# A change to a kernel

A Trainium2 kernel in raw Bass for eight cores. Each change is traced through the code before it is run; then its result is given, and at the end why.

## The inputs

From the reference program:

~~~python
D_MODEL = 1024
BATCH = 1
SEQ = 1024
DEPTH = 1
SSM_EXPAND = 2
SSM_D_INNER = SSM_EXPAND * D_MODEL
SSM_HEAD_DIM = 64
SSM_HEADS = SSM_D_INNER // SSM_HEAD_DIM
SSM_GROUPS = 8
SSM_STATE = 128
SSM_CONV = 4
SSM_CHUNK = 256
SSM_XBC = SSM_D_INNER + 2 * SSM_GROUPS * SSM_STATE
SC_WIDTH = D_MODEL
SC_CONV = 3
D_IN_PROJ = SSM_D_INNER + SSM_XBC + SSM_HEADS + 4 * SC_WIDTH
SPLIT_Z = SSM_D_INNER
SPLIT_XBC = SPLIT_Z + SSM_XBC
SPLIT_DT = SPLIT_XBC + SSM_HEADS
SPLIT_SCB = SPLIT_DT + SC_WIDTH
SPLIT_SCC = SPLIT_SCB + SC_WIDTH
SPLIT_SCX = SPLIT_SCC + SC_WIDTH
N_BRANCH = 2
DN_ALPHA = (2 * DEPTH) ** 0.25
DN_BETA = (8 * DEPTH) ** -0.25
LN_EPS = 1e-5
RMS_EPS = 1e-5
DT_MIN = 1e-3
DT_MAX = 1e-1
kernel_name = "hybrid_ssd_shortconv_gated_merge"
_drawn_inputs = setup_inputs
def setup_inputs(seed: int = 0) -> dict:
    key = jax.random.key(seed)
    ks = jax.random.split(key, 20)
    f32 = jnp.float32
    nrm = lambda k, shape, sc: jax.random.normal(k, shape, f32) * sc
    u_dt = jax.random.uniform(ks[7], (DEPTH, SSM_HEADS), f32)
    dt0 = jnp.exp(u_dt * (math.log(DT_MAX) - math.log(DT_MIN)) + math.log(DT_MIN))
    dt_bias = dt0 + jnp.log(-jnp.expm1(-dt0))
    return {
        "x": nrm(ks[0], (BATCH, SEQ, D_MODEL), 1.0),
        "c": nrm(ks[1], (BATCH, D_MODEL), 1.0),
        "w_mod": nrm(ks[2], (DEPTH, D_MODEL, 3 * D_MODEL), 0.5 * D_MODEL ** -0.5),
        "b_mod": nrm(ks[3], (DEPTH, 3 * D_MODEL), 0.01),
        "w_in": nrm(ks[4], (DEPTH, D_MODEL, D_IN_PROJ), D_MODEL ** -0.5),
        "conv_ssm_w": nrm(ks[5], (DEPTH, SSM_CONV, SSM_XBC), SSM_CONV ** -0.5),
        "conv_ssm_b": nrm(ks[6], (DEPTH, SSM_XBC), 0.01),
        "dt_bias": dt_bias,
        "a_log": jnp.log(jax.random.uniform(ks[8], (DEPTH, SSM_HEADS), f32, 1.0, 16.0)),
        "d_skip": 1.0 + nrm(ks[9], (DEPTH, SSM_HEADS), 0.1),
        "ssm_norm_w": 1.0 + nrm(ks[10], (DEPTH, SSM_D_INNER), 0.1),
        "conv_sc_w": nrm(ks[11], (DEPTH, SC_CONV, SC_WIDTH), SC_CONV ** -0.5),
        "w_branch_a": nrm(ks[12], (DEPTH, SSM_D_INNER, D_MODEL), DN_BETA * SSM_D_INNER ** -0.5),
        "w_branch_b": nrm(ks[13], (DEPTH, SC_WIDTH, D_MODEL), DN_BETA * SC_WIDTH ** -0.5),
        "w_gate": nrm(ks[14], (DEPTH, D_MODEL, N_BRANCH * D_MODEL), D_MODEL ** -0.5),
        "b_gate": nrm(ks[15], (DEPTH, N_BRANCH * D_MODEL), 0.01),
        "w_out": nrm(ks[16], (DEPTH, D_MODEL, D_MODEL), DN_BETA * D_MODEL ** -0.5),
        "ln_g": 1.0 + nrm(ks[17], (DEPTH, D_MODEL), 0.1),
        "ln_b": nrm(ks[18], (DEPTH, D_MODEL), 0.01),
    }
def setup_inputs(seed=0):
    import zlib
    import numpy as np
    out = dict(_drawn_inputs(seed))
    spreads = {}
    factors = {'b_mod': 8.0,
     'conv_ssm_b': 8.0,
     'd_skip': 8.0,
     'ssm_norm_w': 6.386,
     'b_gate': 30.065,
     'ln_b': 5.848}
    for name, (base, spread) in spreads.items():
        noise = np.random.default_rng([zlib.crc32(name.encode()), seed]).standard_normal(out[name].shape)
        drawn = base * np.exp(spread * noise) if base else spread * noise
        out[name] = __import__('jax').numpy.asarray(drawn.astype(out[name].dtype))
    for name, factor in factors.items():
        out[name] = (out[name] * factor).astype(out[name].dtype)
    return out
~~~

## The kernel

This version passes the check below. Parts that the changes do not touch are left out, as marked.

~~~python
import numpy as np
import concourse.bass as bass
from concourse import mybir
F32 = mybir.dt.float32
F32R = mybir.dt.float32r
ALU = mybir.AluOpType
ACT = mybir.ActivationFunctionType
N_CORES = 8
P = 128
SEQ = 1024
D = 1024
KT = D // P
CH = SEQ // P
OWN = SEQ - P
HALF = 512
INNER = 2 * D
GROUPS = 8
GW = INNER // GROUPS
HEADS = 32
HPG = HEADS // GROUPS
HD = INNER // HEADS
HALO = 4
WIN = P + HALO
LN_EPS = 1e-5
RMS_EPS = 1e-5
ALPHA = 2.0 ** 0.25
X_COL = INNER
B_COL = X_COL + INNER
C_COL = B_COL + GROUPS * P
DT_COL = C_COL + GROUPS * P
SCB_COL = DT_COL + HEADS
SCC_COL = SCB_COL + D
SCX_COL = SCC_COL + D
SCG_COL = SCX_COL + D
CONV_W = 0
CONV_B = CONV_W + 4 * 32
SC_W = CONV_B + 32
B_MOD = SC_W + 3 * 8
NORM_W = B_MOD + 16
C_VEC = NORM_W + 16
MASK = C_VEC + 8
N_PAR = MASK + CH
R_DTB, R_ALOG, R_DSKIP, R_GATE = 0, HEADS, 2 * HEADS, 3 * HEADS
R_MOD = R_GATE + 2 * D
R_LNG = R_MOD + D
R_LNB = R_LNG + D
R_C = R_LNB + D
N_ROWS = R_C + D
RAW, RING = 3, 5
TAIL_RAW = 4
AHEAD = RING - 1
CV = 2
X_BY_SCALAR = 6
MOD_RING = 2
WIN_RING = 3
LO_PARTS = 2
LO_COLS = HALF // LO_PARTS
def schedule():
# ... lines 59 to 65 left out
        21: ([("WA", 10), ("C", 7)], [("SCX", 7), ("WA", 11)]), 22: ([], [("GT", 1)]),
    }
    gate_mods = {5: (0,), 7: (1,), 8: (2,), 10: (3,), 11: (4,), 13: (5,), 14: (6,), 16: (7,), 17: (8,)}
    between = {16: [("qT", 0)], 19: [("gate", 0)], 22: [("qT", 1)]}
    jobs = [("first", 0), ("lo", ("P", 2, 0)), ("tap", 0), ("tap", 1),
            ("conv", 0), ("dt", 0), ("conv", 1), ("P", 2), ("dtT", 0), ("Q", 2), ("T", 0),
            ("tap", 2), ("C", 0), ("decay", 0), ("SCC", 0), ("hi", ("P", 3, 0)),
            ("conv", 2), ("Z", 0), ("T", 1), ("SCX", 0)]
    for i in range(3, 3 * GROUPS - 1):
        g, r = divmod(i, 3)
        jobs += [("P", i)] + (between.get(i, []) if r else [("A", g - 1)]) + [("Q", i), ("T", i - 1), ("tap", i)]
        jobs += own[i][0] + [("conv", i)] + own[i][1]
        jobs += [("mod", m) for m in gate_mods.get(i, ())] + [(("state", "y", "yT")[r], g - 1)]
        jobs += [("rms", g - 1)] if r == 2 else []
    i, g = 3 * GROUPS - 1, GROUPS - 1
    jobs += [("P", i), ("rms", g - 1), ("yT", g - 1), ("Q", i), ("tap", i), ("conv", i), ("hi", ("WA", 2 * g - 1, 0)),
             ("T", i - 1), ("WA", 2 * g - 2), ("GT", 0), ("T", i), ("A", g), ("WA", 2 * g - 1),
             ("state", g), ("WB", 0), ("y", g), ("WB", 1), ("yT", g), ("WB", 2), ("rms", g), ("WA", 2 * g), ("mix", 0),
             ("WB", 3), ("mT", 0), ("WA", 2 * g + 1), ("mix", 1), ("WO", 0), ("mT", 1), ("WO", 2), ("WO", 1), ("WO", 3)]
    return jobs
WINDOWS = ("C", "SCC", "SCX")
N_UNITS = {"first": 2, "P": 1, "Z": 4, "SG": 4, "SB": 4, "GT": 4,
           "WB": 2, "WA": 1, "WO": 2}
WHOLE = ("WB", "WO")
N_TFILLS = {"dt": 2, "dtT": 1, "decay": 1, "T": 2, "A": 1, "state": 1, "y": 1, "yT": 1, "qT": 1, "mT": 1, "gate": 2}
N_OFILLS = {"C": 1, "SCC": 1, "SCX": 1, "Z": 1, "SG": 1, "SB": 1, "GT": 1, "WB": 1, "WA": 1, "WO": 1}
def numbered():
    unit, tfill, ofill = {}, {}, {}
    n = t = o = 0
    for job in schedule():
        unit[job], tfill[job], ofill[job] = n, t, o
        n += N_UNITS.get(job[0], 0)
        t += N_TFILLS.get(job[0], 0)
        if job[0] in ("WB", "WO") and job[1] % 2:
            ofill[job] = ofill[(job[0], job[1] - 1)]
        else:
            o += N_OFILLS.get(job[0], 0)
    return unit, tfill, ofill, n
def tile_kind(i):
    return divmod(i, 3)
def conv_tile(i):
    g, r = tile_kind(i)
    return 16 + g if r == 0 else 2 * g + r - 1
def build(nc, x, par_in, rows_in, w_mod, w_mod_gate, w_dt, w_units, w_windows, out):
    jobs = schedule()
    unit, tfill, ofill, n_units = numbered()
    vector_units = [unit[(i[0], i[1])] + i[2] for kind, i in jobs if kind == "lo"]
    whole_units = [unit[job] + k for job in jobs if job[0] in WHOLE for k in range(N_UNITS[job[0]])]
    def lo_by_vector(n):
        return n in vector_units
    def slot_before(n):
        return max(m for m in range(n % RING, n, RING) if m not in whole_units)
    def split_count(n):
        return sum(m not in whole_units for m in range(n + 1))
    def lo_value(n):
        return sum(lo_by_vector(m) == lo_by_vector(n) and m not in whole_units for m in range(n + 1))
    top = [1152]
    def place(name, shape, dt=F32, at=None):
        size = (4 * int(np.prod(shape[1:])) + 31) // 32 * 32
        where = top[0] if at is None else at
        if at is None:
            top[0] += size
        return nc.alloc_sbuf_tensor_at(name, shape, dt, offset=where)
# ... lines 129 to 148 left out
    acc_g = place("acc_g", [P, D], at=xt_at + 24576)
# ... lines 150 to 187 left out
    dt_m = place("dt_m", [P, CH, HEADS])
    a_t = place("a_t", [P, CH, HEADS], at=small_at + 9 * 1024)
    a_hi = place("a_hi", [P, HEADS], F32R)
    a_lo = place("a_lo", [P, HEADS])
    wdec = place("wdec", [P, CH, HEADS])
    dec_in = place("dec_in", [P, HEADS])
    shift = place("shift", [P, KT])
    scale1 = place("scale1", [P, KT])
    stats = place("stats", [P, 2, 2, 6])
    mv = place("mv", [P, CH, 2])
    rstd = place("rstd", [P, CH])
    shift_x = place("shift_x", [P, CH], at=xw_at + 7424)
    sq = place("sq", [P, GROUPS])
    y_rstd = place("y_rstd", [P, GROUPS])
    eps = place("eps", [P, 2])
    stats_e, mv_e, rstd_e = stats[:, 0, :, :], mv[:, 0, :], rstd[:, 0:1]
    assert top[0] <= nc.sbuf_usable_end, (top[0], nc.sbuf_usable_end)
    raw_tail = place("raw_tail", [P, 2 * TAIL_RAW, 1024], at=u_at + 32 * 1024)
    mx = place("mx", [P, D], at=u_at)
    m_f = place("m_f", [P, KT, P], at=u_at + 4096)
    res = place("res", [P, D], at=u_at + 12288)
    ob = place("ob", [P, D], at=u_at + 16384)
    mb = place("mb", [P, D], at=u_at + 24576)
    x_own = place("x_own", [P, D], at=u_at + 8192)
    lng_b = place("lng_b", [P, D], at=u_at + 20480)
    lnb_b = place("lnb_b", [P, D], at=u_at + 28672)
    pair = [nc.alloc_psum_tensor(f"pair{k}", [P, SEQ], F32) for k in range(2)]
    tbs = nc.alloc_psum_tensor("tbs", [P, SEQ], F32)
    tb = [tbs[:, HALF * k:HALF * (k + 1)] for k in range(2)]
    ows = nc.alloc_psum_tensor("ows", [P, SEQ], F32)
    ow = [ows[:, HALF * k:HALF * (k + 1)] for k in range(2)]
    S = nc.alloc_semaphore
    consts = S("consts")
    par_in_s, heads_in, wdt_in = S("par_in"), S("heads_in"), S("wdt_in")
    x_in = [S(f"x_in{k}") for k in range(CH)]
    mod_in = [S(f"mod_in{k}") for k in range(MOD_RING)]
    raw_in = [S(f"raw_in{k}") for k in range(RAW + TAIL_RAW)]
    win_in, win_used = [S(f"win_in{k}") for k in range(WIN_RING)], S("windows_multiplied")
    uwin_s, uwin_ready = S("u_window_copied"), S("u_window_masked")
    hi_done, lo_pool, lo_vec = S("hi_done"), S("lo_by_pool"), S("lo_by_vector")
    wdt_hi_s, wdt_lo_s = S("wdt_hi_done"), S("wdt_lo_done")
    used = S("units_multiplied")
    t_filled, t_free = S("t_filled"), [S("t_free0"), S("t_free1")]
    o_free = [S("o_free0"), S("o_free1")]
    ln_s, var_s, root_s, rstd_s = S("ln_steps"), S("variance_and_eps"), S("inverse_root"), S("rstd_ready")
    xn_act, xn_vec, xn_pool = S("x_normed_act"), S("x_normed_vec"), S("x_normed_pool")
    sc_in, c_in, c_bank_s = [S(f"w_sc_in{k}") for k in range(KT)], S("c_row_in"), S("c_broadcast")
    mod_ready, gate_s, b1_s = S("mod_ready"), S("gate_steps"), S("scale_bias_plus_one")
    x_filled, uf_s, uhi_s, ulo_s, um_s = S("x_filled"), S("u_written"), S("u_hi"), S("u_lo"), S("u_masked")
    ulo_vec, um_vec = S("u_lo_by_vector"), S("u_masked_by_vector")
    tap_s, conv_s, silu_s = S("first_tap"), S("taps_added"), S("tile_ready")
    dt_sum_s, dts, dta, exp_a_s = S("dt_parts_added"), S("dt_steps"), S("dt_act_steps"), S("exp_a_ready")
    bo_s = S("b_own_copied")
    c_s, c_ready, v_s = S("c_taps"), S("c_ready"), S("v_steps")
    am_s = S("am_ready")
    st_s, m_s, comb_s, sq_s = S("state_copied"), S("m_ready"), S("combine_steps"), S("squared")
    ms_s, y_rstd_s = S("y_mean_square"), S("y_rstd_ready")
    yhi_s = S("y_hi_written")
    tg_s = S("tg_ready")
    bg_in, late_in = S("gate_block_bias_in"), S("late_in")
    mb_s, mx_s, fin_s = S("mix_prepared"), S("mixed"), S("final_steps")
    out_ready, out_s = S("out_weighted"), S("out_stored")
    GT_ORDER = [i for kind, i in jobs if kind == "GT"]
    win_jobs = [job for job in jobs if job[0] in WINDOWS]
    win_count = win_jobs.index
    tail = unit[("WA", 2 * GROUPS - 3)]
    def raw_slot(n):
        m = n - tail
        if m < 0:
            return n % RAW
        turn = m % (RAW + TAIL_RAW)
        return RAW + turn if turn < TAIL_RAW else (tail - RAW + turn - TAIL_RAW) % RAW
    def raw_loads(n):
        return sum(raw_slot(m) == raw_slot(n) for m in range(n + 1))
    def raw_unit(n):
        slot = raw_slot(n)
        if slot < RAW:
            return raw[:, slot, :].rearrange("p (j c) -> p j c", j=2)
        return raw_tail[:, 2 * (slot - RAW):2 * (slot - RAW) + 2, 0:HALF]
    def hi_unit(n):
        return w_hi[:, n % RING, :].rearrange("p (j c) -> p j c", j=2)
    def lo_unit(n):
        return w_lo[:, n % RING, :].rearrange("p (j c) -> p j c", j=2)
    def last_unit(job):
        return unit[job] + N_UNITS[job[0]] - 1
    def wait_used(eng, job):
        eng.wait_ge(used, last_unit(job) + 1)
    def wait_window(eng, job):
        eng.wait_ge(win_used, win_count(job) + 1)
    def wait_t(eng, t):
        eng.wait_ge(t_filled, t + 1)
    def wait_t_read(eng, t):
        eng.wait_ge(t_free[t % 2], t // 2 + 1)
    def wait_o_read(eng, o):
        eng.wait_ge(o_free[o % 2], o // 2 + 1)
    def wait_lo(eng, n):
        eng.wait_ge(lo_vec if lo_by_vector(n) else lo_pool, lo_value(n))
    def u_lo(tensor_tensor, eng, kt, t, done, masked):
        hs = slice(HALF * t, HALF * (t + 1))
        eng.wait_ge(uhi_s, kt + 1)
        parts = LO_PARTS if t == 0 else 1
        for part in range(parts):
            cs = slice(HALF * t + HALF // parts * part, HALF * t + HALF // parts * (part + 1))
            last = tensor_tensor(u2[:, 1, kt, cs], uf[:, kt % 2, cs], u2[:, 0, kt, cs], ALU.subtract)
        last.then_inc(done, 1)
        eng.wait_ge(done, kt + 1)
        ends = u2[:, :, kt, hs].rearrange("p a (c n) -> p a c n", c=4)[:, :, :, P - HALO:P]
        mask = par[:, MASK + 4 * t:MASK + 4 * t + 4].unsqueeze(2).unsqueeze(1).broadcast_to([P, 2, 4, HALO])
        tensor_tensor(ends, ends, mask, ALU.mult).then_inc(masked, 1)
    def bg_of(k):
        return bg_last if k == len(GT_ORDER) - 1 else bg_row
    def heads_of(row, g, n=HPG, h0=0):
        return row[:, HPG * g + h0:HPG * g + h0 + n]
    with nc.Block() as block:
        @block.sync
        def _(sp):
            def load_gate_mod(m):
                if m >= MOD_RING:
                    sp.wait_ge(gate_s, m - MOD_RING + 1)
                if m < KT:
                    sp.dma_start(wm[:, m % MOD_RING, :], w_mod_gate[m]).then_inc(mod_in[m % MOD_RING], 16)
                else:
                    sp.dma_start(wm[0:1, m % MOD_RING, :], rows_in[0:1, R_MOD:R_MOD + D]).then_inc(mod_in[m % MOD_RING], 16)
            def load_unit(n):
                if tail <= n < tail + TAIL_RAW:
                    wait_used(sp, ("P", 3 * GROUPS - 1))
                elif n >= RAW:
                    before = n - (RAW + TAIL_RAW if n >= tail else RAW)
                    if before in whole_units:
                        sp.wait_ge(used, before + 1)
                    else:
                        wait_lo(sp, before)
                sp.dma_start(raw_unit(n), w_units[n].rearrange("p (j c) -> p j c", j=2)).then_inc(raw_in[raw_slot(n)], 16)
            def load_x(first, end):
                for c in range(first, end):
                    sp.dma_start(xt[:, c, :], x[P * c:P * (c + 1), :]).then_inc(x_in[c], 16)
            def load_mod(kt):
                for a in range(2):
                    sp.dma_start(w_sc[:, a, kt, :], w_mod[kt, a]).then_inc(sc_in[kt], 16)
            sp.dma_start(par[:], par_in).then_inc(par_in_s, 16)
            sp.dma_start(c_row[:], rows_in[0:1, R_C:R_C + D]).then_inc(c_in, 16)
            load_x(0, CH)
            load_unit(0)
            load_mod(0)
            load_unit(1)
            for kt in range(1, KT):
                load_mod(kt)
            sp.dma_start(wdt_raw[:], w_dt).then_inc(wdt_in, 16)
            sp.dma_start(heads_row[:], rows_in[0:1, 0:R_GATE].partition_broadcast(P).rearrange("p a d -> p (a d)")
                         ).then_inc(heads_in, 16)
            def load_window(job):
                k = win_count(job)
                if k >= WIN_RING:
                    sp.wait_ge(win_used, k - WIN_RING + 1)
                sp.dma_start(w_win[:, k % WIN_RING, :], w_windows[k]).then_inc(win_in[k % WIN_RING], 16)
            gt_loaded = [0]
            def load_gate_bias():
                k = gt_loaded[0]
                gt_loaded[0] += 1
                if k == len(GT_ORDER) - 1:
                    sp.wait_ge(gate_s, KT + 1)
                elif k:
                    wait_o_read(sp, ofill[("GT", GT_ORDER[k - 1])])
                sp.dma_start(bg_of(k)[:],
                             rows_in[0:1, R_GATE + HALF * GT_ORDER[k]:R_GATE + HALF * (GT_ORDER[k] + 1)]
                             .partition_broadcast(P).rearrange("p a d -> p (a d)")).then_inc(bg_in, 16)
            mod_at = {}
            for m in range(KT + 1):
                slot = [i for kind, i in jobs[:jobs.index(("mod", m))] if kind == "P"][-1]
                mod_at.setdefault(unit[("P", slot)], []).append(m)
            gt_at = {unit[("GT", b)]: b for b in GT_ORDER}
            win_at = {}
            for k, job in enumerate(win_jobs):
                slot_free = unit[win_jobs[k - WIN_RING]] + RING if k >= WIN_RING else 0
                win_at.setdefault(max(unit[job], slot_free), []).append(job)
            for n in range(2, n_units):
                for m in mod_at.get(n, []):
                    load_gate_mod(m)
                if n in gt_at:
                    load_gate_bias()
                if n == unit[("WO", 0)]:
                    wait_o_read(sp, ofill[("GT", 0)])
                    sp.dma_start(x_own[:], x[OWN:SEQ, :]).then_inc(late_in, 16)
                    for dst, r0 in ((lng_b, R_LNG), (lnb_b, R_LNB)):
                        sp.dma_start(dst[:], rows_in[0:1, r0:r0 + D].partition_broadcast(P).rearrange("p a d -> p (a d)")
                                     ).then_inc(late_in, 16)
                for job in win_at.get(n, []):
                    load_window(job)
                load_unit(n)
            for b in range(2):
                h = slice(HALF * b, HALF * (b + 1))
                sp.wait_ge(fin_s, 8 + b)
                sp.dma_start(out[:, h], ob[:, h]).then_inc(out_s, 16)
            sp.wait_ge(out_s, 32)
        @block.scalar
        def _(act):
            a_ = nc.scalar
            split = [0]
            def split_hi(upto):
                while split[0] <= min(upto, n_units - 1):
                    n = split[0]
                    split[0] += 1
                    if n in whole_units:
                        continue
                    act.wait_ge(raw_in[raw_slot(n)], 16 * raw_loads(n))
                    if n >= RING:
                        act.wait_ge(used, slot_before(n) + 1)
                    a_.copy(hi_unit(n), raw_unit(n)).then_inc(hi_done, 1)
            def normalise(c):
                act.wait_ge(rstd_s, c // (CH // 2) + 1)
                a_.activation(xt[:, c, :], xt[:, c, :], ACT.Identity, bias=shift_x[:, c:c + 1],
                              scale=rstd[:, c:c + 1]).then_inc(xn_act, 1)
            def u_fill(kt):
                act.wait_ge(x_filled, kt + 1)
                act.wait_ge(mod_ready, 2 * kt + 2)
                if kt >= 2:
                    act.wait_ge(ulo_s, kt - 1)
                    act.wait_ge(ulo_vec, kt - 1)
                    act.wait_ge(uwin_s, kt - 1)
                a_.activation(uf[:, kt % 2, :], tbs[:], ACT.Identity, bias=shift[:, kt:kt + 1],
                              scale=scale1[:, kt:kt + 1]).then_inc(uf_s, 1)
                act.wait_ge(uf_s, kt + 1)
                a_.copy(u2[:, 0, kt, :], uf[:, kt % 2, :]).then_inc(uhi_s, 1)
                a_.copy(u_win[:, kt, :], uf[:, kt % 2, SEQ - WIN:SEQ]).then_inc(uwin_s, 1)
            for c in range(CH // 2):
                normalise(c)
# ... lines 414 to 424 left out
            for job in jobs:
# ... lines 426 to 438 left out
                elif kind == "tap":
                    ct = conv_tile(i)
                    wait_used(act, ("first", 0) if i < 2 else ("P", i))
                    if i == 0:
                        act.wait_ge(uwin_s, KT)
# ... lines 444 to 464 left out
                elif kind == "T" and tile_kind(i)[1] == 0:
# ... lines 466 to 516 left out
        def _(pool):
            g_ = nc.gpsimd
            g_.memset(mhalf[:], -0.5).then_inc(consts, 1)
            g_.memset(ones[:], 1.0).then_inc(consts, 1)
            pool.wait_ge(consts, 2)
            g_.affine_select(out=ident[:], in_=ones[:], compare_op=ALU.is_equal, fill=0.0, base=0,
                             pattern=[[-1, P]], channel_multiplier=1).then_inc(consts, 1)
            g_.affine_select(out=tri[:], in_=ones[:], compare_op=ALU.is_ge, fill=0.0, base=0,
                             pattern=[[1, P]], channel_multiplier=-1).then_inc(consts, 1)
            g_.affine_select(out=strict[:], in_=ones[:], compare_op=ALU.is_gt, fill=0.0, base=0,
                             pattern=[[-1, P]], channel_multiplier=1).then_inc(consts, 1)
            pool.wait_ge(consts, 5)
            g_.tensor_copy(strict_r[:], strict[:]).then_inc(consts, 1)
            def split_lo(n):
                pool.wait_ge(hi_done, split_count(n))
                for j in range(2):
                    for h in range(LO_PARTS):
                        cs = slice(LO_COLS * h, LO_COLS * (h + 1))
                        last = g_.tensor_tensor(lo_unit(n)[:, j, cs], raw_unit(n)[:, j, cs], hi_unit(n)[:, j, cs],
                                                ALU.subtract)
                last.then_inc(lo_pool, 1)
            roots = [0]
            def inverse_root(out, var, scale, eps, root, done):
                roots[0] += 1
                g_.tensor_scalar(ms[:, 0:root], var, scale, eps, ALU.mult, ALU.add).then_inc(var_s, 1)
                pool.wait_ge(var_s, roots[0])
                g_.tensor_tensor(out, ms[:, 0:root], mhalf[:, 0:root], ALU.pow).then_inc(done, 1)
            def x_rstd(half):
                cs = slice(CH // 2 * half, CH // 2 * (half + 1))
                pool.wait_ge(ln_s, 3 * CH // 2 * (half + 1))
                inverse_root(rstd[:, cs], mv[:, cs, 1], 1.0, LN_EPS, CH // 2, root_s)
            def y_root(g):
                pool.wait_ge(sq_s, g + 1)
                inverse_root(y_rstd[:, g:g + 1], sq[:, g:g + 1], 1.0 / GW, RMS_EPS, 1, y_rstd_s)
            pool.wait_ge(par_in_s, 16)
            x_rstd(0)
            x_rstd(1)
            pool.wait_ge(rstd_s, 2)
            g_.tensor_scalar(xt[:, CH - 1, :], xt[:, CH - 1, :], rstd[:, CH - 1:CH], shift_x[:, CH - 1:CH], ALU.mult, ALU.add
                             ).then_inc(xn_pool, 1)
            split_lo(0)
            for kt in range(KT):
                u_lo(g_.tensor_tensor, pool, kt, 0, ulo_s, um_s)
                if kt == 0:
                    split_lo(1)
                if kt == KT - 1:
                    pool.wait_ge(wdt_hi_s, 1)
                    g_.tensor_tensor(wdt[:, :, HEADS:2 * HEADS], wdt_raw[:], wdt[:, :, 0:HEADS], ALU.subtract
                                     ).then_inc(wdt_lo_s, 1)
            am_at = {unit[("P", min(3 * g + 3, 3 * GROUPS - 1))]: g for g in range(GROUPS)}
            root_at = {unit[("WA", 2 * g)]: g for g in range(GROUPS - 2)}
            root_at[unit[("WA", 2 * GROUPS - 4)]] = GROUPS - 2
            root_at[unit[("WA", 2 * GROUPS - 1)]] = GROUPS - 1
            for n in range(2, n_units):
                if not lo_by_vector(n) and n not in whole_units:
                    split_lo(n)
                if n in root_at:
                    y_root(root_at[n])
                if n in am_at:
                    g = am_at[n]
                    pool.wait_ge(dts, 13)
                    wait_t(pool, tfill[("decay", 0)])
                    if g:
                        wait_t(pool, tfill[("A", g - 1)])
                    for am, a_own in ((am_hi, a_hi), (am_lo, a_lo)):
                        g_.tensor_tensor(am[:], tri[:].unsqueeze(1).broadcast_to([P, HPG, P]),
                                         heads_of(a_own, g).unsqueeze(2).broadcast_to([P, HPG, P]), ALU.mult
                                         ).then_inc(am_s, 1)
            pool.wait_ge(fin_s, 7)
            inverse_root(rstd_e, mv_e[:, 1:2], 1.0, LN_EPS, 1, root_s)
        @block.vector
        def _(dve):
            v = nc.vector
            dve.wait_ge(par_in_s, 16)
            def x_rstd(half):
                cs = slice(CH // 2 * half, CH // 2 * (half + 1))
                dve.wait_ge(root_s, half + 1)
                v.scalar_tensor_tensor(out=shift_x[:, cs], in0=mv[:, cs, 0], scalar=-1.0, in1=rstd[:, cs],
                                       op0=ALU.mult, op1=ALU.mult).then_inc(rstd_s, 1)
            def x_stats(c):
                dve.wait_ge(x_in[c], 16)
                if c >= 2:
                    dve.wait_ge(ln_s, 3 * (c - 1))
                for k in range(2):
                    v.bn_stats(stats[:, c % 2, k, :], xt[:, c, HALF * k:HALF * (k + 1)]).then_inc(ln_s, 1)
                dve.wait_ge(ln_s, 3 * c + 2)
                v.bn_aggr(mv[:, c, :], stats[:, c % 2, :, :].rearrange("p a b -> p (a b)")).then_inc(ln_s, 1)
            def add_mod(kt):
                dve.wait_ge(sc_in[kt], 32)
                if kt == 0:
                    dve.wait_ge(c_bank_s, 1)
                    dve.wait_ge(b1_s, 1)
                for a, start, total in ((0, par[:, B_MOD + kt:B_MOD + kt + 1], shift), (1, b_scale1[:, kt:kt + 1], scale1)):
                    v.tensor_tensor_reduce(out=w_sc[:, a, kt, :], in0=w_sc[:, a, kt, :], in1=ows[:], scale=1.0, scalar=start,
                                           op0=ALU.mult, op1=ALU.add, accum_out=total[:, kt:kt + 1]).then_inc(mod_ready, 1)
            def add_gate_mod(m):
                dve.wait_ge(mod_in[m % MOD_RING], 16 * (m // MOD_RING + 1))
                rows = wm[:, m % MOD_RING, :]
                if m:
                    dve.wait_ge(gate_s, m)
                if m == 0:
                    v.tensor_scalar(acc_g[:], rows, par[:, C_VEC:C_VEC + 1], None, ALU.mult).then_inc(gate_s, 1)
                elif m < KT:
                    v.scalar_tensor_tensor(out=acc_g[:], in0=rows, scalar=par[:, C_VEC + m:C_VEC + m + 1], in1=acc_g[:],
                                           op0=ALU.mult, op1=ALU.add).then_inc(gate_s, 1)
                else:
                    v.tensor_tensor(acc_g[0:1, :], acc_g[0:1, :], rows[0:1, :], ALU.add).then_inc(gate_s, 1)
            def split_lo(n):
                dve.wait_ge(hi_done, split_count(n))
                v.tensor_tensor(lo_unit(n), raw_unit(n), hi_unit(n), ALU.subtract).then_inc(lo_vec, 1)
            v.tensor_scalar(b_scale1[:], par[:, B_MOD + KT:B_MOD + 2 * KT], 1.0, None, ALU.add).then_inc(b1_s, 1)
            for c in range(CH // 2 + 1):
                x_stats(c)
# ... lines 630 to 647 left out
                def done(ins):
                    step[0] += 1
                    ins.then_inc(dts, 1)
# ... lines 651 to 687 left out
            for job in jobs:
# ... lines 689 to 710 left out
                elif kind == "T" and tile_kind(i)[1]:
# ... lines 712 to 780 left out
                elif kind == "y":
# ... lines 782 to 793 left out
                    dve.wait_ge(comb_s, 4 * i + 2)
                    v.tensor_tensor(yt[:], yt[:], bank[:, GW:2 * GW], ALU.add).then_inc(t_free[t % 2], 1)
                    wait_t_read(dve, t)
                    wait_o_read(dve, ofill[("Z", i // 2)])
# ... lines 798 to 806 left out
                elif kind == "WA":
# ... lines 808 to 813 left out
                    if g:
                        wait_o_read(dve, ofill[("WA", i - 2)])
                        ins = v.scalar_tensor_tensor(out=ya[:, h], in0=ow[o % 2][:], scalar=y_rstd[:, g:g + 1],
                                                     in1=ya[:, h], op0=ALU.mult, op1=ALU.add)
# ... lines 818 to 820 left out
                elif kind == "mix":
                    job = ("WA", 2 * GROUPS - 2 + i)
                    o, h = ofill[job], slice(HALF * i, HALF * (i + 1))
                    wait_used(dve, job)
                    dve.wait_ge(y_rstd_s, GROUPS)
                    v.scalar_tensor_tensor(out=mx[:, h], in0=ow[o % 2][:], scalar=y_rstd[:, GROUPS - 1:GROUPS],
                                           in1=tg[:, h], op0=ALU.mult, op1=ALU.mult).then_inc(o_free[o % 2], 1)
                    wait_o_read(dve, o)
                    dve.wait_ge(mb_s, 4 * i + 4)
                    v.tensor_tensor(mx[:, h], mx[:, h], mb[:, h], ALU.add).then_inc(mx_s, 1)
                elif kind == "WB":
                    b = i // 2
                    h = slice(HALF * b, HALF * (b + 1))
                    if i % 2 == 0:
                        dve.wait_ge(tg_s, 4)
                        v.tensor_scalar(tg[:, h], tg[:, h], 1.0, None, ALU.add).then_inc(mb_s, 1)
                        wait_o_read(dve, ofill[("WA", 2 * GROUPS - 4 + b)])
                        dve.wait_ge(mb_s, 4 * b + 1)
                        v.tensor_tensor(ya[:, h], ya[:, h], tg[:, h], ALU.mult).then_inc(mb_s, 1)
                    else:
                        wait_used(dve, job)
                        v.scalar_tensor_tensor(out=mb[:, h], in0=tg[:, D + HALF * b:D + HALF * (b + 1)], scalar=1.0,
                                               in1=ow[o % 2][:], op0=ALU.add, op1=ALU.mult).then_inc(o_free[o % 2], 1)
                        wait_o_read(dve, o)
                        dve.wait_ge(mb_s, 4 * b + 2)
                        v.tensor_tensor(mb[:, h], mb[:, h], ya[:, h], ALU.add).then_inc(mb_s, 2)
                elif kind == "qT":
                    wait_t(dve, t)
                    wait_o_read(dve, ofill[("SCX", 4 * i + 3)])
                    v.tensor_tensor(h_f[:, 4 * i:4 * i + 4, :].rearrange("p c n -> p (c n)"), tb[t % 2][:],
                                    v_sc[:, 4 * i:4 * i + 4, :].rearrange("p c n -> p (c n)"), ALU.mult
                                    ).then_inc(t_free[t % 2], 1)
                elif kind == "WO" and i % 2:
                    b = i // 2
                    h = slice(HALF * b, HALF * (b + 1))
                    wait_used(dve, job)
                    dve.wait_ge(late_in, 48)
                    wait_t_read(dve, tfill[("gate", 0)] + b)
                    v.scalar_tensor_tensor(out=res[:, h], in0=ow[o % 2][:], scalar=0.5, in1=acc_g[:, h],
                                           op0=ALU.mult, op1=ALU.mult).then_inc(fin_s, 1)
                    dve.wait_ge(fin_s, 3 * b + 1)
                    v.scalar_tensor_tensor(out=res[:, h], in0=x_own[:, h], scalar=ALPHA, in1=res[:, h], op0=ALU.mult,
                                           op1=ALU.add).then_inc(fin_s, 1)
                    dve.wait_ge(fin_s, 3 * b + 2)
                    v.bn_stats(stats_e[:, b, :], res[:, h]).then_inc(fin_s, 1)
            dve.wait_ge(fin_s, 6)
            v.bn_aggr(mv_e, stats_e.rearrange("p a b -> p (a b)")).then_inc(fin_s, 1)
            dve.wait_ge(fin_s, 7)
            for b in range(2):
                h = slice(HALF * b, HALF * (b + 1))
                v.scalar_tensor_tensor(out=res[:, h], in0=res[:, h], scalar=mv_e[:, 0:1], in1=lng_b[:, h],
                                       op0=ALU.subtract, op1=ALU.mult).then_inc(out_ready, 1)
            for b in range(2):
                h = slice(HALF * b, HALF * (b + 1))
                dve.wait_ge(out_ready, b + 1)
                dve.wait_ge(root_s, 3)
                v.scalar_tensor_tensor(out=ob[:, h], in0=res[:, h], scalar=rstd_e[:, 0:1], in1=lnb_b[:, h],
                                       op0=ALU.mult, op1=ALU.add).then_inc(fin_s, 1)
        @block.tensor
        def _(pe):
            mm = nc.tensor.matmul
            tr = nc.tensor.transpose
            def three(bank, s_hi, s_lo, m_hi, m_lo, start, stop):
                mm(bank, s_hi, m_hi, start=start, stop=False)
                mm(bank, s_hi, m_lo, start=False, stop=False)
                return mm(bank, s_lo, m_hi, start=False, stop=stop)
            def tile_part(n, i, h, ks):
                s, hs = n % RING, slice(HALF * h, HALF * (h + 1))
                for k in ks:
                    f = slice(P * k, P * (k + 1))
                    last = three(pair[i % 2][:, hs], w_hi[:, s, f], w_lo[:, s, f], u2[:, 0, k, hs], u2[:, 1, k, hs],
                                 k == 0, k == KT - 1)
                return last
            def unit_block(bank, n, j, hi, lo):
                wait_lo(pe, n)
                for k in (2 * j, 2 * j + 1):
                    s, cs = n % RING, slice(HALF * (k % 2), HALF * (k % 2 + 1))
                    last = three(bank[:], hi[:, k, :], lo[:, k, :], w_hi[:, s, cs], w_lo[:, s, cs], k == 0, k == KT - 1)
                last.then_inc(used, 1)
            def whole_block(bank, n, j, rows):
                pe.wait_ge(raw_in[raw_slot(n)], 16 * raw_loads(n))
                for k in (2 * j, 2 * j + 1):
                    last = mm(bank[:], rows[:, k, :], raw_unit(n)[:, k % 2, :], start=k == 0, stop=k == KT - 1)
                last.then_inc(used, 1)
            def t_bank(t):
                if t >= 2:
                    wait_t_read(pe, t - 2)
                return tb[t % 2]
            def o_bank(o):
                if o >= 2:
                    wait_o_read(pe, o - 2)
                return ow[o % 2]
            def x_transposes(kt):
                if kt:
                    pe.wait_ge(uf_s, kt)
                for c in range(CH):
                    if kt == 0 and c % 4 == 0:
                        pe.wait_ge(xn_act, X_BY_SCALAR if c else CH // 2)
                    if kt == 0 and c == X_BY_SCALAR:
                        pe.wait_ge(xn_vec, CH - 1 - X_BY_SCALAR)
                        pe.wait_ge(xn_pool, 1)
                    last = tr(tbs[:, P * c:P * (c + 1)], xt[:, c, P * kt:P * (kt + 1)], ident[:])
                last.then_inc(x_filled, 1)
            def first_tile(n, k):
                wait_lo(pe, n)
                for h in range(2):
                    pe.wait_ge(um_vec if h else um_s, k + 1)
                    last = tile_part(n, n, h, (k,))
                if k == KT - 1:
                    last.then_inc(used, 1)
# ... lines 931 to 941 left out
            for job in jobs:
# ... lines 943 to 956 left out
                elif kind == "Q":
                    tile_part(unit[("P", i)], i, 1, range(KT)).then_inc(used, 1)
                elif kind == "dtT":
                    bank = t_bank(t)
                    for k in range(2):
                        wait_t_read(pe, tfill[("dt", 0)] + k)
                    for c in range(CH):
                        last = tr(bank[:, 2 * HEADS * c:2 * HEADS * (c + 1)], dt_raw[:, P * c:P * (c + 1)],
                                  ident[0:2 * HEADS, 0:2 * HEADS])
                    last.then_inc(t_filled, 1)
                elif kind == "decay":
# ... lines 968 to 970 left out
                    for d in range(1, CH - 1):
                        mm(bank[:, 0:HEADS * (CH - 1 - d)], ones[:], a_t[:, d:CH - 1, :], start=False, stop=d == CH - 2)
                    mm(bank[:, 256:256 + HEADS], tri[:], a_t[:, CH - 1, :], start=True, stop=True).then_inc(t_filled, 1)
                elif kind == "T":
                    pe.wait_ge(silu_s, i + 1)
# ... lines 976 to 979 left out
                                      cv[:, i % CV, HALF * h + P * c:HALF * h + P * (c + 1)], ident[:])
                        last.then_inc(t_filled, 1)
                elif kind in WINDOWS:
                    bank, w = o_bank(o), win_count(job)
                    pe.wait_ge(win_in[w % WIN_RING], 16 * (w // WIN_RING + 1))
                    if w == 0:
                        pe.wait_ge(uwin_ready, 1)
                    for k in range(KT):
                        last = mm(bank[:, 0:WIN], w_win[:, w % WIN_RING, P * k:P * (k + 1)], u_win[:, k, :],
                                  start=k == 0, stop=k == KT - 1)
                    last.then_inc(win_used, 1)
                elif kind in ("Z", "SG", "SB", "GT"):
                    bank = o_bank(o)
                    for j in range(4):
                        unit_block(bank, n + j, j, u2[:, 0, :, OWN:SEQ], u2[:, 1, :, OWN:SEQ])
                elif kind in ("WB", "WO"):
                    bank = ow[o % 2] if i % 2 else o_bank(o)
                    for j in range(2):
                        if kind == "WB":
                            wait_t_read(pe, tfill[("qT", i % 2)])
                        else:
                            wait_t_read(pe, tfill[("mT", i % 2)])
                        whole_block(bank, n + j, 2 * (i % 2) + j, h_f if kind == "WB" else m_f)
                elif kind == "A":
                    bank = t_bank(t)
                    pe.wait_ge(am_s, 2 * i + 2)
                    mm(bank[:], strict_r[:], am_hi[:].rearrange("p h l -> p (h l)"), start=True, stop=False)
                    mm(bank[:], strict_r[:], am_lo[:].rearrange("p h l -> p (h l)"), start=False, stop=True
                       ).then_inc(t_filled, 1)
                elif kind == "state":
                    bank = t_bank(t)
                    for r in range(3):
                        for k in range(2):
                            wait_t_read(pe, tfill[("T", 3 * i + r)] + k)
                    pe.wait_ge(bo_s, i + 1)
                    pe.wait_ge(c_ready, i + 1)
                    for c in range(CH - 1):
                        mm(bank[:, 0:GW], bt[:, c, :], xw[:, c, :], start=c == 0, stop=c == CH - 2)
                    mm(bank[:, GW:GW + P], b_own[:], c_own[:, i % 2, :], start=True, stop=True).then_inc(t_filled, 1)
                elif kind == "y":
                    bank = t_bank(t)
# ... lines 1021 to 1033 left out
                elif kind == "WA":
                    g = i // 2
                    bank, s = o_bank(o), n % RING
                    wait_t_read(pe, tfill[("yT", g)])
                    wait_lo(pe, n)
                    for j in range(2):
# ... lines 1040 to 1061 left out
    def stationary(w):
        return [w.reshape(KT, P, P).transpose(1, 0, 2).reshape(P, KT * P)]
    def moving(w):
        return [w[2 * P * j:2 * P * (j + 1)].reshape(2, P, HALF).transpose(1, 0, 2).reshape(P, 2 * HALF)
                for j in range(w.shape[0] // (2 * P))]
    def prefix(i):
        g, r = tile_kind(i)
        c0 = B_COL + P * g if r == 0 else X_COL + GW * g + P * (r - 1)
        return stationary(w_in[:, c0:c0 + P])
    units, windows = [], []
    for kind, i in schedule():
# ... lines 1073 to 1076 left out
        elif kind in WINDOWS:
            c0 = {"C": C_COL, "SCC": SCC_COL, "SCX": SCX_COL}[kind] + P * i
            windows += stationary(w_in[:, c0:c0 + P])
        elif kind in ("Z", "SG", "SB"):
# ... lines 1081 to 1092 left out
def kernel(**inputs):
# ... lines 1094 to 1097 left out
    columns = lambda row: row.reshape(-1, P).T
# ... lines 1099 to 1112 left out
    for core in range(N_CORES):
# ... lines 1114 to 1121 left out
    given = {name: nc.dram_tensor(name, value.shape, F32, kind="ExternalInput").ap() for name, value in in_maps[0].items()}
    out = nc.dram_tensor("out", (P, D), F32, kind="ExternalOutput").ap()
# ... lines 1124 to 1128 left out
~~~

## The check

Each version is built for the chip and then run in the instruction-level simulator with its race detector on. The run must end, and the outputs must be finite and agree with the reference within bounds. A version can fail by a data race, a semaphore race, a deadlock, NaN or inf, wrong values, a read of memory that it has not written, or a refusal by the build. The simulator fills memory that was never written with NaN and refuses most reads of bytes that still belong to an earlier tile.

## Change 1, to the kernel above

~~~diff
--- before.py
+++ after.py
@@ -13,6 +13,7 @@
 CH = SEQ // P
 OWN = SEQ - P
 HALF = 512
+QUARTER = 256
 INNER = 2 * D
 GROUPS = 8
 GW = INNER // GROUPS
@@ -78,9 +79,9 @@
         jobs += [("mod", m) for m in gate_mods.get(i, ())] + [(("state", "y", "yT")[r], g - 1)]
         jobs += [("rms", g - 1)] if r == 2 else []
     i, g = 3 * GROUPS - 1, GROUPS - 1
-    jobs += [("P", i), ("rms", g - 1), ("yT", g - 1), ("Q", i), ("tap", i), ("conv", i), ("hi", ("WA", 2 * g - 1, 0)),
-             ("T", i - 1), ("WA", 2 * g - 2), ("GT", 0), ("T", i), ("A", g), ("WA", 2 * g - 1),
-             ("state", g), ("WB", 0), ("y", g), ("WB", 1), ("yT", g), ("WB", 2), ("rms", g), ("WA", 2 * g), ("mix", 0),
+    jobs += [("rms", g - 1), ("P", i), ("yT", g - 1), ("Q", i), ("tap", i), ("hi", ("WA", 2 * g - 1, 0)), ("conv", i),
+             ("T", i - 1), ("WA", 2 * g - 2), ("GT", 0), ("T", i), ("WA", 2 * g - 1), ("A", g),
+             ("state", g), ("WB", 0), ("y", g), ("WB", 1), ("yT", g), ("rms", g), ("WB", 2), ("WA", 2 * g), ("mix", 0),
              ("WB", 3), ("mT", 0), ("WA", 2 * g + 1), ("mix", 1), ("WO", 0), ("mT", 1), ("WO", 2), ("WO", 1), ("WO", 3)]
     return jobs
 WINDOWS = ("C", "SCC", "SCX")
@@ -200,7 +201,7 @@
     sq = place("sq", [P, GROUPS])
     y_rstd = place("y_rstd", [P, GROUPS])
     eps = place("eps", [P, 2])
-    stats_e, mv_e, rstd_e = stats[:, 0, :, :], mv[:, 0, :], rstd[:, 0:1]
+    stats_e, mv_e, rstd_e = stats[:].rearrange("p a b c -> p (a b) c"), mv[:, 0, :], rstd[:, 0:1]
     assert top[0] <= nc.sbuf_usable_end, (top[0], nc.sbuf_usable_end)
     raw_tail = place("raw_tail", [P, 2 * TAIL_RAW, 1024], at=u_at + 32 * 1024)
     mx = place("mx", [P, D], at=u_at)
@@ -244,7 +245,7 @@
     ms_s, y_rstd_s = S("y_mean_square"), S("y_rstd_ready")
     yhi_s = S("y_hi_written")
     tg_s = S("tg_ready")
-    bg_in, late_in = S("gate_block_bias_in"), S("late_in")
+    bg_in, x_own_in, late_in, last_s = S("gate_block_bias_in"), S("x_own_in"), S("late_in"), S("last_columns")
     mb_s, mx_s, fin_s = S("mix_prepared"), S("mixed"), S("final_steps")
     out_ready, out_s = S("out_weighted"), S("out_stored")
     GT_ORDER = [i for kind, i in jobs if kind == "GT"]
@@ -365,18 +366,18 @@
                     load_gate_mod(m)
                 if n in gt_at:
                     load_gate_bias()
-                if n == unit[("WO", 0)]:
+                if n == unit[("WO", 1)]:
                     wait_o_read(sp, ofill[("GT", 0)])
-                    sp.dma_start(x_own[:], x[OWN:SEQ, :]).then_inc(late_in, 16)
-                    for dst, r0 in ((lng_b, R_LNG), (lnb_b, R_LNB)):
-                        sp.dma_start(dst[:], rows_in[0:1, r0:r0 + D].partition_broadcast(P).rearrange("p a d -> p (a d)")
-                                     ).then_inc(late_in, 16)
+                    sp.dma_start(x_own[:], x[OWN:SEQ, :]).then_inc(x_own_in, 16)
                 for job in win_at.get(n, []):
                     load_window(job)
                 load_unit(n)
+            for dst, r0 in ((lng_b, R_LNG), (lnb_b, R_LNB)):
+                sp.dma_start(dst[:], rows_in[0:1, r0:r0 + D].partition_broadcast(P).rearrange("p a d -> p (a d)")
+                             ).then_inc(late_in, 16)
             for b in range(2):
                 h = slice(HALF * b, HALF * (b + 1))
-                sp.wait_ge(fin_s, 8 + b)
+                sp.wait_ge(fin_s, 12 + b)
                 sp.dma_start(out[:, h], ob[:, h]).then_inc(out_s, 16)
             sp.wait_ge(out_s, 32)
         @block.scalar
@@ -565,8 +566,8 @@
                                      ).then_inc(wdt_lo_s, 1)
             am_at = {unit[("P", min(3 * g + 3, 3 * GROUPS - 1))]: g for g in range(GROUPS)}
             root_at = {unit[("WA", 2 * g)]: g for g in range(GROUPS - 2)}
-            root_at[unit[("WA", 2 * GROUPS - 4)]] = GROUPS - 2
-            root_at[unit[("WA", 2 * GROUPS - 1)]] = GROUPS - 1
+            root_at[last_unit(("GT", 0))] = GROUPS - 2
+            root_at[last_unit(("WB", 3))] = GROUPS - 1
             for n in range(2, n_units):
                 if not lo_by_vector(n) and n not in whole_units:
                     split_lo(n)
@@ -582,7 +583,7 @@
                         g_.tensor_tensor(am[:], tri[:].unsqueeze(1).broadcast_to([P, HPG, P]),
                                          heads_of(a_own, g).unsqueeze(2).broadcast_to([P, HPG, P]), ALU.mult
                                          ).then_inc(am_s, 1)
-            pool.wait_ge(fin_s, 7)
+            pool.wait_ge(fin_s, 11)
             inverse_root(rstd_e, mv_e[:, 1:2], 1.0, LN_EPS, 1, root_s)
         @block.vector
         def _(dve):
@@ -852,20 +853,23 @@
                                     ).then_inc(t_free[t % 2], 1)
                 elif kind == "WO" and i % 2:
                     b = i // 2
-                    h = slice(HALF * b, HALF * (b + 1))
-                    wait_used(dve, job)
-                    dve.wait_ge(late_in, 48)
+                    dve.wait_ge(x_own_in, 16)
                     wait_t_read(dve, tfill[("gate", 0)] + b)
-                    v.scalar_tensor_tensor(out=res[:, h], in0=ow[o % 2][:], scalar=0.5, in1=acc_g[:, h],
-                                           op0=ALU.mult, op1=ALU.mult).then_inc(fin_s, 1)
-                    dve.wait_ge(fin_s, 3 * b + 1)
-                    v.scalar_tensor_tensor(out=res[:, h], in0=x_own[:, h], scalar=ALPHA, in1=res[:, h], op0=ALU.mult,
-                                           op1=ALU.add).then_inc(fin_s, 1)
-                    dve.wait_ge(fin_s, 3 * b + 2)
-                    v.bn_stats(stats_e[:, b, :], res[:, h]).then_inc(fin_s, 1)
-            dve.wait_ge(fin_s, 6)
+                    for first, groups, before in ([(0, 2, 0)] if b == 0 else [(2, 1, 4), (3, 1, 7)]):
+                        h = slice(QUARTER * first, QUARTER * (first + groups))
+                        dve.wait_ge(last_s, max(first, 1))
+                        v.scalar_tensor_tensor(out=res[:, h], in0=ows[:, h], scalar=0.5, in1=acc_g[:, h],
+                                               op0=ALU.mult, op1=ALU.mult).then_inc(fin_s, 1)
+                        dve.wait_ge(fin_s, before + 1)
+                        v.scalar_tensor_tensor(out=res[:, h], in0=x_own[:, h], scalar=ALPHA, in1=res[:, h], op0=ALU.mult,
+                                               op1=ALU.add).then_inc(fin_s, 1)
+                        dve.wait_ge(fin_s, before + 2)
+                        for k in range(first, first + groups):
+                            v.bn_stats(stats_e[:, k, :], res[:, QUARTER * k:QUARTER * (k + 1)]).then_inc(fin_s, 1)
+            dve.wait_ge(fin_s, 10)
             v.bn_aggr(mv_e, stats_e.rearrange("p a b -> p (a b)")).then_inc(fin_s, 1)
-            dve.wait_ge(fin_s, 7)
+            dve.wait_ge(fin_s, 11)
+            dve.wait_ge(late_in, 32)
             for b in range(2):
                 h = slice(HALF * b, HALF * (b + 1))
                 v.scalar_tensor_tensor(out=res[:, h], in0=res[:, h], scalar=mv_e[:, 0:1], in1=lng_b[:, h],
@@ -992,6 +996,25 @@
                     bank = o_bank(o)
                     for j in range(4):
                         unit_block(bank, n + j, j, u2[:, 0, :, OWN:SEQ], u2[:, 1, :, OWN:SEQ])
+                elif kind == "WO" and i:
+                    bank = ow[o % 2] if i % 2 else o_bank(o)
+                    wait_t_read(pe, tfill[("mT", i % 2)])
+                    for j in range(2):
+                        pe.wait_ge(raw_in[raw_slot(n + j)], 16 * raw_loads(n + j))
+                    def columns(cs, n0, ks):
+                        for k in ks:
+                            last = mm(bank[:, cs], m_f[:, k, :], raw_unit(n0 + (k % 4) // 2)[:, k % 2, cs], start=k == 0,
+                                      stop=k == KT - 1)
+                        return last
+                    low, high, half = slice(0, QUARTER), slice(QUARTER, HALF), KT // 2
+                    if i == 1:
+                        columns(slice(0, HALF), n, range(half, KT)).then_inc(last_s, 1)
+                    elif i == 2:
+                        columns(low, n, range(half))
+                    else:
+                        columns(low, n, range(half, KT)).then_inc(last_s, 1)
+                        columns(high, unit[("WO", 2)], range(half))
+                        columns(high, n, range(half, KT)).then_inc(last_s, 1)
                 elif kind in ("WB", "WO"):
                     bank = ow[o % 2] if i % 2 else o_bank(o)
                     for j in range(2):
~~~

### Trace

1. The hunks in order.
   - `QUARTER = 256` is added.
   - The last part of `schedule()` is reordered: `rms` 6 goes before `P` 23, `hi` before `conv` 23, `WA` 13 before `A` 7, and `rms` 7 before `WB` 2.
   - `stats_e` becomes [P, 4, 6] over the same `stats` bytes.
   - Semaphores `x_own_in` and `last_s` are new.
   - `x_own` is loaded at `WO` 1; `lng_b` and `lnb_b` are loaded after the unit loop; the store waits on 12 and 13.
   - `root_at` gets two new keys, and the pool waits for 11.
   - The vector `WO` code works on columns 0:512, 512:768 and 768:1024 of `ows`.
   - The tensor engine gets a separate branch for `WO` 1, 2 and 3, counted in `last_s` instead of `used`.

2. Do `ows` columns name the banks that the matmuls write? Fills before `WO` are 24 for the windows, 4 Z, 2 SG, 2 SB, 4 GT, 16 WA and 2 WB (odd ones share), which is 54. These job counts follow from the widths, since the head of `schedule` is left out. `WO` 0 and 1 then have o = 54 in `ow[0]`, and `WO` 2 and 3 have o = 55 in `ow[1]`. So `ows[:, 0:512]` is `WO` 0/1 and `ows[:, 512:1024]` is `WO` 2/3. The names match.

3. Are the weight indices right? `raw_unit(n0 + (k % 4) // 2)[:, k % 2, cs]` gives, for k = 4, 5, 6, 7, unit n0 rows 0 and 1, then unit n0+1 rows 0 and 1. `whole_block` gave the same. For the high columns, k = 0..3 uses `unit[("WO", 2)]`, which holds the first contraction half of column half 1. All eight k are summed once for each column range.

4. Is the slot of `WO` 2 overwritten before its second reading? With N units, `WO` 0 has N-8 and N-7, `WO` 2 has N-6 and N-5, `WO` 1 has N-4 and N-3, and `WO` 3 has N-2 and N-1. The tail rotates over 7 slots, so N-6 would be replaced only by N+1, which does not exist. N-1 replaces N-8, and `sp.wait_ge(used, before + 1)` asks for N-7. `WO` 0 still runs `whole_block` and raises `used` to N-6 in all. The missing later increments have no printed waiter, since the vector's `wait_used(dve, job)` went with them.

5. Do the counters agree? `last_s` is 1 after `WO` 1, 2 after the low part of `WO` 3, and 3 after the high part; the waits are max(0,1)=1, 2 and 3. `fin_s` reaches 1, 2, 3, 4 for the first half, then 5, 6, 7, then 8, 9, 10. The waits `before + 1` and `before + 2` are 1 and 2, 5 and 6, 8 and 9. `bn_aggr` waits for 10 and makes 11; the pool waits for 11; the stores wait for 12 and 13. Four `bn_stats` of 256 elements go to separate rows of `stats_e`, 24 floats in total. These counts hold.

6. Do the late loads touch live bytes? `x_own` lies at `u_at + 8192`, `lng_b` at +20480, `lnb_b` at +28672. The sync queue has passed `wait_o_read(sp, ofill[("GT", 0)])` before all three, and GT 0 is the last printed reader of `u2`. The vector waits for `x_own_in` 16 and `late_in` 32, that is the full counts of one and two DMAs. Closed.

7. Can the earlier `hi` stop the queues? Let GT 0 begin at unit m. Then `P` 23 is m-2, `WA` 12 is m-1 and `WA` 13 is m+4. `slot_before(m+4)` is m-1, so ScalarE waits until `WA` 12 has been multiplied. On the tensor queue `P` 23, `yT`, `Q`, `T` 22 and `WA` 12 come first. `T` 22 asks for `silu_s` 23, given by tile 22, not by conv 23. The bank for `T` 22 asks for reads of `y` 6 and `yT` 6. No printed line ties this to ScalarE's conv 23. The ScalarE lines for these jobs are left out, so this rests on the printed side.

8. Can the new pool roots block? `y_root(6)` comes after the GT 0 splits and needs `sq_s` 7 from `rms` 6, now earlier. GT 0's last slot waits for unit m-2, already multiplied at `P`/`Q` 23. `WA` 13 needs the read of `WA` 12, which needs `y_rstd_s` 7, and GT 0 does not wait for `WA` 13. `y_root(7)` comes after the `WA` 14 split and before that of `WA` 15, with `rms` 7 already ahead of `WB` 2. No cycle appears.

9. Is accumulation in `ow[1]` right with two column groups? `WO` 2 starts the low group with `start=True` at k = 0, and the tensor queue finishes it at k = 7 of `WO` 3. Only afterwards does `columns(high, unit[("WO", 2)], range(half))` start at k = 0. That clears the bank's written-bits but not the data, and no further low matmul follows. Values are right if the low data are read undisturbed.

10. What separates the vector read of the low columns from the high matmuls? The producer says:
`columns(low, n, range(half, KT)).then_inc(last_s, 1)`
`columns(high, unit[("WO", 2)], range(half))`.
Nothing stands between them: the raw waits and `wait_t_read(pe, tfill[("mT", 1)])` came at the job's start. When `last_s` becomes 2, the vector passes `dve.wait_ge(last_s, max(first, 1))` for first = 2 and reads `in0=ows[:, h]`, columns 512:768. The tensor engine then has eight matmuls to columns 768:1024.

11. Do these touch one bank? `ows` has 1024 fp32 per partition, two banks of 2048 bytes. Columns 512:768 are bytes 0:1024 of the second bank, and 768:1024 are bytes 1024:2048 of the same one. Both operands span all 128 partitions, so all quadrants coincide. The Trainium skill's PSUM page states that a TensorE write and a VectorE read of one bank and quadrant at the same time is a collision, even at disjoint columns; the hardware does not arbitrate. The vector read has no wait for `last_s` 3, and the high matmuls have no wait for `fin_s`. The two are unordered.

12. Could the vector be so late that they never meet? It first handles columns 0:512, released by `last_s` 1 at the end of `WO` 1, when the tensor engine still has four low and eight high matmuls of 256 columns. That may shift the read but gives no ordering in the code. The first-half read itself is safe: it is in `ow[0]`, and all later matmuls go to `ow[1]`. The third read, behind `last_s` 3, is safe too.

13. Weighing: indices, counters, slot reuse and the late loads hold, and no deadlock shows in the printed lines. The one fault is the quarter split inside the bank of `ow[1]`: the vector's read of 512:768 against the tensor engine's writes to 768:1024, with no semaphore between them. The forecast is a PSUM bank conflict reported as a race; a pass would require the check to judge only overlapping bytes.

Verdict before the run: it fails with a data race (chance of passing: 22 in 100).

### Result

The version failed with a data race.

~~~text
PsumBankConflict: PSUM bank conflict (core 0): DVE READ(ows) and the earlier PE WRITE(ows) both use PSUM bank 7, partitions 0-31, and nothing orders them: the earlier instruction is PE instruction #2228 and engine DVE is only synchronized with PE instructions through #2220.
Prior Instruction I-5338 :  PE Matmult out=[dt.float32@ows_set+768:[[1024, 128], [1, 256]]] in=[dt.float32@raw_51_set+1792:[[3072, 128], [1, 256]], dt.float32@m_f_126_set+896:[[1024, 128], [1, 128]]] start_tensor_calc=False stop_tensor_calc=True tile_size=(128, 128) tile_position=(0, 0)  update:S[last_columns]++1
Current Instruction I-2576 : DVE TensorScalarPtr wait:S[last_columns]>=2 out=[dt.float32@res_127_set+512:[[1024, 128], [1, 256]]] in=[dt.float32@ows_set+512:[[1024, 128], [1, 256]], 0.5, dt.float32@acc_g_64_set+512:[[1024, 128], [1, 256]]] op0=AluOpType.mult reverse0=False op1=AluOpType.mult reverse1=False apply_transpose=False is_tensor_scalar_addr=False is_scalar_tensor_tensor=True is_tensor_tensor_scan=False negate_second_output=False  update:S[final_steps]++1
~~~

## Trying a fix

Steps 10 and 11 of the trace found this fault. DVE's read of `ows+512` waits for `S[last_columns]>=2`, given by PE #2220. The matmul to `ows+768` is PE #2228, the last of the eight high matmuls, in the same PSUM bank 7. A repair needs another bank or an order.

~~~diff
--- before.py
+++ after.py
@@ -859,5 +859,6 @@
                         h = slice(QUARTER * first, QUARTER * (first + groups))
                         dve.wait_ge(last_s, max(first, 1))
-                        v.scalar_tensor_tensor(out=res[:, h], in0=ows[:, h], scalar=0.5, in1=acc_g[:, h],
+                        src = slice(QUARTER, HALF) if first == 3 else h
+                        v.scalar_tensor_tensor(out=res[:, h], in0=ows[:, src], scalar=0.5, in1=acc_g[:, h],
                                                op0=ALU.mult, op1=ALU.mult).then_inc(fin_s, 1)
                         dve.wait_ge(fin_s, before + 1)
@@ -1014,4 +1015,6 @@
                     else:
                         columns(low, n, range(half, KT)).then_inc(last_s, 1)
+                        pe.wait_ge(fin_s, 1)
+                        bank = ow[0]
                         columns(high, unit[("WO", 2)], range(half))
                         columns(high, n, range(half, KT)).then_inc(last_s, 1)
~~~

The high columns now go to `ow[0]`, columns 256:512, after `fin_s` 1 shows that its first half was read. The vector reads the low columns from `ow[1]` meanwhile, and the high ones after `last_s` 3. The new wait closes no cycle: the vector's first step needs only `last_s` 1, `x_own_in` and the gate read, none behind the high matmuls. The `start=True` clears bits over data already read. A later hidden fault remains a small risk. Chance of passing: 91 in 100.

The patched version passed the check.

The run confirms that no bank conflict or other fault remains in the simulator; the patched version was not run on a chip. The patch cures the fault: the low-column read and the high matmuls use different banks. `fin_s` 1 follows the read of all 512 columns of `ow[0]`, the first half of the output and not of the bank. The patch gives up the overlap of the high matmuls with that read. Waiting for `last_s` 3 before the low read would also mend it, but would serialize that read behind the high matmuls.

## Why change 1 failed

The Trainium skill's PSUM page sets the rule: a TensorE write and a VectorE read must not meet in one bank and quadrant, whatever their columns. Before the change, `wait_used(dve, job)` held the vector back until every matmul of that bank was done.

On a chip an overlap raises PSUM_COLLISION and mostly returns wrong data; whether timing brings them together is not run.

The trace in hindsight. The forecast was right, by the real cause. Steps 10 and 11 decided it.

Steps 2, 7 and 8 lean on left-out lines: the fill total on the head of `schedule()`, the rest on ScalarE and vector code. The message confirms the parity of step 2, since `WO` 3 writes `ows` from 768. The patched version keeps the counters, slot reuse, late loads and reordered jobs, and its pass supports steps 3 to 8 in the simulator. Step 12 rightly refused to take the vector's lateness as an order.

To carry over. When one PSUM bank's output is split into column groups so that a reader can start early, check that the code orders every matmul of a later group that writes that bank in the reader's quadrants before or after the read; disjoint columns do not separate them.
